# A change to a kernel

A Trainium2 kernel in raw Bass. Each change is traced through the code before it is run; then its result is given, and at the end why.

## The inputs

From the reference program:

~~~python
D_MODEL = 1024
BATCH = 1
SEQ = 512
DEPTH = 2
DEC_BATCH = 1
DEC_SEQ = 64
PAST_LEN = 256
CHUNK = 64
Q_BLOCK = 128
H_A = 8
HD_A = 64
W_A = H_A * HD_A
H_B = 8
HD_B = 64
W_B = H_B * HD_B
H_IDX = 8
D_IDX = 64
MAX_SELECT = 256
N_BUCKETS = 32
MAX_DISTANCE = 128
LN_EPS = 1e-5
ALPHA = (2 * DEPTH) ** 0.25
BETA = (8 * DEPTH) ** -0.25
SB_SCALE = HD_A ** -0.5
ATT_SCALE = HD_B ** -0.5
SPLIT_SIZES = (W_A, W_A, W_A, W_A, W_B, HD_B, HD_B, W_B, H_IDX * D_IDX, D_IDX, H_IDX, D_MODEL, D_MODEL)
D_IN = 4 * W_A + 2 * W_B + 2 * HD_B + H_IDX * D_IDX + D_IDX + H_IDX + 2 * D_MODEL
kernel_name = 'stickbreak_dsa_hybrid_stream_step'
_drawn_inputs = setup_inputs
def setup_inputs(seed: int = 0) -> dict:
    key = jax.random.key(seed)
    ks = jax.random.split(key, 18)
    nrm = jax.random.normal
    f32 = jnp.float32
    col_scale = jnp.concatenate([jnp.full((n,), s, f32) for n, s in zip(
        SPLIT_SIZES, (1.0, 1.0, BETA, 1.0, 1.0, 1.0, BETA, 1.0, 1.0, 1.0, 1.0, 1.0, 1.0))])
    return {
        'x_prompt': nrm(ks[0], (BATCH, SEQ, D_MODEL), f32),
        'x_sample': nrm(ks[1], (DEC_BATCH, DEC_SEQ, D_MODEL), f32),
        'cache_sb_k': nrm(ks[2], (DEPTH, DEC_BATCH, PAST_LEN, H_A, HD_A), f32),
        'cache_sb_v': BETA * nrm(ks[3], (DEPTH, DEC_BATCH, PAST_LEN, H_A, HD_A), f32),
        'cache_dsa_k': nrm(ks[4], (DEPTH, DEC_BATCH, PAST_LEN, HD_B), f32),
        'cache_dsa_v': BETA * nrm(ks[5], (DEPTH, DEC_BATCH, PAST_LEN, HD_B), f32),
        'cache_idx_k': nrm(ks[6], (DEPTH, DEC_BATCH, PAST_LEN, D_IDX), f32),
        'ln_in_g': 1.0 + 0.02 * nrm(ks[7], (D_MODEL,), f32),
        'ln_in_b': 0.02 * nrm(ks[8], (D_MODEL,), f32),
        'w_in': nrm(ks[9], (DEPTH, D_MODEL, D_IN), f32) * (D_MODEL ** -0.5) * col_scale,
        'b_in': 0.02 * nrm(ks[10], (DEPTH, D_IN), f32),
        'w_proj_a': nrm(ks[11], (DEPTH, W_A, D_MODEL), f32) * (W_A ** -0.5),
        'w_proj_b': nrm(ks[12], (DEPTH, W_B, D_MODEL), f32) * (W_B ** -0.5),
        'w_out': nrm(ks[13], (DEPTH, D_MODEL, D_MODEL), f32) * (D_MODEL ** -0.5) * BETA,
        'ln_g': 1.0 + 0.02 * nrm(ks[14], (DEPTH, D_MODEL), f32),
        'ln_b': 0.02 * nrm(ks[15], (DEPTH, D_MODEL), f32),
        'rel_bias': 0.2 * nrm(ks[16], (N_BUCKETS, H_B), f32),
    }
def setup_inputs(seed=0):
    import zlib
    import numpy as np
    out = dict(_drawn_inputs(seed))
    spreads = {}
    factors = {'cache_sb_k': 8.0,
     'cache_sb_v': 8.0,
     'cache_dsa_k': 5.506,
     'cache_dsa_v': 4.447,
     'cache_idx_k': 4.958,
     'ln_in_g': 2.79,
     'ln_in_b': 2.923,
     'w_proj_b': 3.886,
     'rel_bias': 8.0}
    for name, (base, spread) in spreads.items():
        noise = np.random.default_rng([zlib.crc32(name.encode()), seed]).standard_normal(out[name].shape)
        drawn = base * np.exp(spread * noise) if base else spread * noise
        out[name] = __import__('jax').numpy.asarray(drawn.astype(out[name].dtype))
    for name, factor in factors.items():
        out[name] = (out[name] * factor).astype(out[name].dtype)
    return out
~~~

## The kernel

This version passes the check below. Parts that the changes do not touch are left out, as marked.

~~~python
import numpy as np
import concourse.bass as bass
from concourse import mybir
from contextlib import ExitStack
D = 1024
DEPTH = 2
SEQ = 512
DEC = 64
PAST = 256
TOK = DEC + SEQ
KEYS = PAST + TOK
NH = 8
HD = 64
W = NH * HD
D_IN = 4 * W + 2 * W + 2 * HD + W + HD + NH + 2 * D
CHUNK = 64
ALPHA = (2 * DEPTH) ** 0.25
LN_EPS = 1e-5
SCALE = HD ** -0.5
N_BUCKETS = 32
MAX_DISTANCE = 128
K8 = D // 128
HALF = TOK // 2
PAIRS = NH // 2
NEG = -1.0e30
SP_CLAMP = 40.0
TAKEN = -3.4e38
BARRED = -3.3e38
TAKEN_BELOW = -3.35e38
SEL_PROMPT = min(256, SEQ // 4)
SEL_SAMPLE = min(256, (PAST + DEC) // 4)
REL = 384
C_QA, C_KA, C_VA, C_GA = 0, W, 2 * W, 3 * W
C_QB = 4 * W
C_KB = C_QB + W
C_GB = C_KB + 2 * HD
C_QI = C_GB + W
C_KI = C_QI + W
C_RA = C_KI + HD + NH
C_RB = C_RA + D
UNITS = ([("KI", 0)] + [("QI", m) for m in range(4)] + [("KV", 0)]
# ... lines 42 to 44 left out
NU = len(UNITS)
U = {x: n for n, x in enumerate(UNITS)}
N_WO = U[("WO", 0)]
N_G = U[("GB", 0)]
N_QA = U[("QA", 0)]
CHUNKS = ([("KI", 0, 1), ("QI", 0, 2), ("QI", 1, 2), ("KV", 0, 1)]
# ... lines 51 to 53 left out
NC = len(CHUNKS)
assert NC % 2 == 0 and NU % 2 == 0
FIRST_UNIT = [sum(c[2] for c in CHUNKS[:n]) for n in range(NC + 1)]
DMAS = [2 if c[0] == "PR" else 1 for c in CHUNKS]
SLOT_DMAS = [sum(DMAS[n] for n in range(s, NC, 2)) for s in range(2)]
CHUNK_OF = [n for n, c in enumerate(CHUNKS) for _ in range(c[2])]
def arrived_at(c):
    return sum(DMAS[n] for n in range(c % 2, c + 1, 2))
GROUP = []
for _k, _m in UNITS[:N_WO]:
    GROUP.append(GROUP[-1] + (2 if UNITS[len(GROUP) - 1][0] == "PR" else 1) if GROUP else 0)
NG = GROUP[-1] + 2
assert NG % 2 == 0
def groups_through(u):
    return GROUP[u] + (2 if UNITS[u][0] == "PR" else 1)
def act_evacs(u):
    return sum(1 for k, _ in UNITS[:u] if k not in ("PR", "GA", "GB"))
N_EV = act_evacs(N_WO)
BIAS_COL = {"QA": 0, "KA": 4, "VA": 8, "GA": 12, "QB": 16, "KV": 20, "GB": 21, "QI": 25, "KI": 29, "RA": 30, "RB": 38}
NBIAS = 46
TILES = [(0, DEC)] + [(DEC + 128 * i, 128) for i in range(4)]
PROMPT_I = [3, 2, 1]
IDX = [("p", i) for i in PROMPT_I] + [("s", 0)]
N_IDX = len(IDX)
BT_ORDER = IDX + [("p", 0)]
N_B = len(BT_ORDER) * NH
NBP = N_B // 2
P_SLOTS = 6
QA_GROUPS = [(n, ks) for n in range(8)
             for ks in (((0, 1, 2, 3), (4, 5, 6, 7)) if n in (0, 7) else ((0, 1, 2), (3, 4, 5), (6, 7)))]
QA_HALF_AT = {p: n for p, (n, ks) in enumerate(QA_GROUPS) if ks[-1] == 7}
def tile_of(kind, i):
    if kind == "s":
        return 0, 0, DEC, 0, PAST + DEC, 0, 0
    at = sum(128 * (j + 1) for j in range(i))
    return i + 1, DEC + 128 * i, 128, PAST + DEC, 128 * (i + 1), 320 + at - 128, 320 + at
N_SC = 320 + 256 + 384 + 512
N_MASK = 320 + 128 + 256 + 384 + 512
TR = [("KV", 0)] + [("KA", m) for m in range(4)] + [("VA", m) for m in range(4)]
TR_AFTER = {U[x] + (2 if x[0] == "KV" else 1): j for j, x in enumerate(TR)}
N_TR = len(TR)
RELUS = 5
A_CHUNKS = 3
NP = PAIRS * A_CHUNKS
A_LAG = 3
A_UNITS = 8
Y_ORDER = [4, 5, 6, 7, 0, 1, 2, 3]
A_TILES = ([(3, 0, 512)], [(2, 0, 384), (0, 384, 128)], [(1, 0, 256)])
A_WIDTH = (1024, 1024, 832)
A_ROWS = ([(0, 512), (512, 512)], [(0, 384), (384, 128), (512, 384), (896, 128)],
          [(0, 256), (256, 256), (512, PAST + DEC)])
HALVES_AT = {p: [p - 1] for p in range(A_LAG - 1, NP)} | {NP: [11, 12], NP + 1: [13, 14], NP + 2: [15]}
A_MASK_AT = (0, 128, 256)
S_HALF = (PAST + DEC) // 2
SS_KEYS = (128, 128, DEC)
def build(nc, A, outs):
    f32, f32r, bf16 = mybir.dt.float32, mybir.dt.float32r, mybir.dt.bfloat16
    ALU, ACT, AX = mybir.AluOpType, mybir.ActivationFunctionType, mybir.AxisListType
    (y_prompt, y_sample, sbk_p, sbv_p, dk_p, dv_p, ik_p, sbk_s, sbv_s, dk_s, dv_s, ik_s) = outs
    x_kept = nc.dram_tensor("x_kept", [128, 5 * D], f32, kind="Internal").ap()
    scratch = nc.dram_tensor("rel_bias_rows", [128, NH, REL], f32, kind="Internal").ap()
    ctx = ExitStack()
    with ctx:
        def sb(name, shape, dt):
            return ctx.enter_context(nc.sbuf_tensor(name, shape, dt))
        def sem(name):
            return ctx.enter_context(nc.semaphore(name))
# ... lines 121 to 126 left out
        qy = sb("qy", [128, 8, TOK], f32)
# ... lines 128 to 130 left out
        before = sb("before", [128, 640], bf16)
# ... lines 132 to 136 left out
        kv_nat = sb("kv_nat", [128, 7, 128], f32)
# ... lines 138 to 148 left out
        REGION = 19712
        with nc.sbuf_tensor("attn", [128, REGION], f32) as attn:
            pass
        with ExitStack() as layout:
            wo_hi = layout.enter_context(nc.sbuf_tensor("wo_hi", [128, 4, 1024], f32r))
            wo_lo = layout.enter_context(nc.sbuf_tensor("wo_lo", [128, 4, 1024], f32r))
# ... lines 155 to 158 left out
        sb("above_late", [128, REGION - 4 * 8 * TOK], f32)
        def view(at, *shape):
            n = int(np.prod(shape))
            assert at + n <= REGION, (at, n)
            v = attn[:, at:at + n]
            if len(shape) == 2:
                v = v.rearrange("p (a b) -> p a b", a=shape[0])
            if len(shape) == 3:
                v = v.rearrange("p (a b c) -> p a b c", a=shape[0], b=shape[1])
            return v
# ... lines 169 to 201 left out
        ps = ctx.enter_context(nc.psum_tensor("ps", [128, 8, 512], f32))
# ... lines 203 to 252 left out
        s_pv = sem("yb_done")
        s_yb = sem("yb_evacuated")
# ... lines 255 to 328 left out
        def sig_slot(kind, m):
            return (4 if (m // 2) % 2 else 0) + (2 if kind == "RB" else 0) + m % 2
        def y_row(i):
            return 4 + i if i < 4 else i - 4
        def y_head(act, L, i):
            if i == Y_ORDER[0]:
                act.wait_ge(s_va_st, L * 32 + 32)
            act.wait_ge(s_gate, L * 8 + Y_ORDER.index(i) + 1)
            nc.scalar.activation(late_y_hi[:, i, :], qy[:, y_row(i), :],
                                 mybir.ActivationFunctionType.Copy).then_inc(s_yhi, 1)
# ... lines 339 to 343 left out
            def weights(c, L):
                sp.wait_ge(s_lo, L * NU + 1 + (FIRST_UNIT[c - 1] if c >= 2 else 0))
                for dst, src in w_chunk(c, L):
                    sp.dma_start(dst, src).then_inc(s_arr[c % 2], 16)
# ... lines 348 to 385 left out
        def _(pe):
# ... lines 387 to 391 left out
            def rel_rows(h0):
                if h0 == 0:
                    pe.wait_ge(s_relw, NH)
                    pe.wait_ge(s_trev, 1)
                else:
                    pe.wait_ge(s_relc, h0)
                for h in range(h0, h0 + 4):
                    mm(ps[:, 4 + h % 4, 0:REL], rel_wide[0:N_BUCKETS, h, :], onehot[0:N_BUCKETS, :],
                       start=True, stop=True).then_inc(s_relp, 1)
# ... lines 401 to 414 left out
            for L in range(DEPTH):
                def wait_evacuated(g):
                    if g >= 2:
                        u = max(n for n in range(N_WO) if GROUP[n] <= g - 2)
                        if UNITS[u][0] == "PR":
                            pe.wait_ge(s_mul, L * 16 + 2 * UNITS[u][1] + g - 2 - GROUP[u] + 1)
                        else:
                            pe.wait_ge(s_ev, L * N_EV + act_evacs(u) + (UNITS[u][0] not in ("GA", "GB")))
                def product(g, stationary, moving, rows_out):
                    n = len(stationary)
                    for half in range(2):
                        out = ps[0:rows_out, 2 * (g % 2) + half, 0:HALF]
                        for k in range(n):
                            (ah, al), (bh, bl) = stationary[k], moving[k]
                            for i, (a, b) in enumerate(((ah, bh), (ah, bl), (al, bh))):
                                last = mm(out, a, b[:, HALF * half:HALF * (half + 1)],
                                          start=(k == 0 and i == 0), stop=(k == n - 1 and i == 2))
                    last.then_inc(s_grp, 1)
# ... lines 433 to 496 left out
                def index_scores(s):
                    ti, h = divmod(s, NH)
                    tt, t0, n, k0, nk, _, _ = tile_of(*IDX[ti])
                    if s >= 4:
                        pe.wait_ge(s_relu, L * NH * N_IDX + s - 2)
                    for hh in range(2):
                        p = slice(64 * hh, 64 * hh + 64)
                        mm(ps[0:n, 4 + (s + hh) % 4, 0:nk], qy[p, h // 2, t0:t0 + n], ki2[p, hh, k0:k0 + nk],
                           start=True, stop=True).then_inc(s_is, 1)
# ... lines 506 to 524 left out
                def to_token_major(j):
                    kind, m = TR[j]
                    pe.wait_ge(s_ev, L * N_EV + act_evacs(U[TR[j]]) + 1)
                    if j >= 2:
                        pe.wait_ge(s_trev, L * N_TR + j - 1)
                    src = {"KV": tmp_T[:, 1, :], "KA": kT_a[:, m, PAST:KEYS], "VA": tmp_T[:, m % 2, :]}[kind]
                    for t in range(5):
                        t0 = TILES[t][0]
                        b = 4 + 2 * (j % 2) + t // 4
                        last = nc.tensor.transpose(ps[:, b, 128 * (t % 4):128 * (t % 4) + 128],
                                                   src[:, t0:t0 + 128], ident)
                    last.then_inc(s_tr, 1)
# ... lines 537 to 546 left out
                pe.wait_ge(s_dup, L * 64 + 64)
                def logits(p):
                    ti, m = divmod(p, PAIRS)
                    tt, t0, n, k0, nk, _, _ = tile_of(*BT_ORDER[ti])
                    if p >= 2:
                        pe.wait_ge(s_rm, L * N_B + 2 * p - 2)
                    for hh in range(2):
                        half = slice(64 * hh, 64 * hh + 64)
                        mm(ps[0:n, (2 * p + hh) % 4, 0:nk], qy[half, 4 + m, t0:t0 + n], kb2[half, hh, k0:k0 + nk],
                           start=True, stop=True).then_inc(s_lg, 1)
                def transpose_probs(s):
                    ti, h = divmod(s, NH)
                    _, _, n, _, nk, _, _ = tile_of(*BT_ORDER[ti])
                    pe.wait_ge(s_pn, L * N_B + s + 1)
                    if s >= 2:
                        pe.wait_ge(s_ptev, L * N_B + s - 1)
                    for b in range((nk + 127) // 128):
                        kn = min(128, nk - 128 * b)
                        last = nc.tensor.transpose(ps[0:kn, 4 + s % 2, n * b:n * b + n],
                                                   prob[0:n, s % P_SLOTS, 128 * b:128 * b + kn], ident[0:n, 0:n])
                    last.then_inc(s_pt, 1)
                def weigh_values(p):
                    ti, m = divmod(p, PAIRS)
                    kind, i = BT_ORDER[ti]
                    _, _, n, _, nk, _, _ = tile_of(kind, i)
                    pe.wait_ge(s_ptev, L * N_B + 2 * p + 2)
                    if p >= 1:
                        pe.wait_ge(s_yb, L * NBP + p)
                    nb = (nk + 127) // 128
                    for b in range(nb):
                        kn = min(128, nk - 128 * b)
                        tile = {0: 5, 1: 6, 2: 0}[b] if kind == "s" else b + 1
                        for hh in range(2):
                            last = mm(ps[64 * hh:64 * hh + 64, 6, 0:n], kv_nat[0:kn, tile, HD:2 * HD],
                                      prob_T[0:kn, (2 * p + hh) % 4, n * b:n * b + n],
                                      start=(b == 0), stop=(b == nb - 1))
                    last.then_inc(s_pv, 1)
                def qa_group(n, ks):
                    u = N_QA + n // 2
                    if ks[0] == 0:
                        if n % 2 == 0:
                            pe.wait_ge(s_lo, L * NU + u + 2)
                            if n == 0:
                                pe.wait_ge(s_trev, L * N_TR + N_TR - 1)
                            else:
                                pe.wait_ge(s_ev, L * N_EV + act_evacs(u))
                        else:
                            pe.wait_ge(s_qhev, L * PAIRS + n // 2 + 1)
                    _, hi, lo = unit_views(u)
                    cols = slice(HALF * (n % 2), HALF * (n % 2) + HALF)
                    for k in ks:
                        for i, (a, b) in enumerate(((hi, xT_hi), (hi, xT_lo), (lo, xT_hi))):
                            last = mm(ps[:, 7, 0:HALF], a[:, k, :], b[:, k, cols],
                                      start=(k == 0 and i == 0), stop=(k == 7 and i == 2))
                    if ks[-1] == 7:
                        last.then_inc(s_grp if n % 2 else s_qh, 1)
                def stick_z(p):
                    m, c = divmod(p, A_CHUNKS)
                    if c == 0:
                        pe.wait_ge(s_ev, L * N_EV + act_evacs(N_QA + m) + 1)
                    if p == 0:
                        pe.wait_ge(s_rm, L * N_B + N_B - 2)
                    else:
                        pe.wait_ge(s_zm, L * NP + p)
                    if c == 2:
                        for n in range(2):
                            mm(ps[:, n, 256:256 + S_HALF], q_s[:, m, :, :],
                                      kT_a[:, m, S_HALF * n:S_HALF * n + S_HALF], start=True, stop=True)
                    for i, at, nk in A_TILES[c]:
                        for hh in range(2):
                            half = slice(64 * hh, 64 * hh + 64)
                            last = mm(ps[:, hh, at:at + nk], q_a[half, m, 128 * i:128 * i + 128],
                                      kT_a[half, m, PAST + DEC:PAST + DEC + nk], start=True, stop=True)
                    last.then_inc(s_z, 1)
                def stick_transpose(p):
                    c = p % A_CHUNKS
                    a = z_slot[p % 3]
                    pe.wait_ge(s_aw, L * NP + p + 1)
                    if p == 0:
                        pe.wait_ge(s_rm, L * N_B + N_B)
                    else:
                        pe.wait_ge(s_wt, L * NP + p)
                    for hh in range(2):
                        for i, at, nk in A_TILES[c]:
                            for b in range(i + 1):
                                src = (256 if c == 2 else 512) * hh + at + 128 * b
                                bank, dst = (2, src) if c == 2 else (2 + hh, at + 128 * b)
                                last = nc.tensor.transpose(ps[:, bank, dst:dst + 128], a[:, src:src + 128], ident)
                    if c == 2:
                        for b, kn in enumerate(SS_KEYS):
                            last = nc.tensor.transpose(ps[0:kn, 3, 128 * b:128 * b + 128],
                                                       a[:, 512 + 128 * b:512 + 128 * b + kn], ident)
                    last.then_inc(s_at, 1)
                def stick_values(p):
                    m, c = divmod(p, A_CHUNKS)
                    wt = wt_slot[p % 2]
                    pe.wait_ge(s_wt, L * NP + p + 1)
                    if p == 0:
                        pe.wait_ge(s_yb, L * NBP + NBP)
                        pe.wait_ge(s_ev, L * N_EV + act_evacs(N_G))
                    elif c == 0:
                        pe.wait_ge(s_ya, L * 2 * PAIRS + 2 * m)
                    for i, at, nk in A_TILES[c]:
                        for b in range(i + 1):
                            for hh in range(2):
                                w = wt[:, 0, 256 * hh + 128 * b:256 * hh + 128 * b + 128] if c == 2 else \
                                    wt[:, hh, at + 128 * b:at + 128 * b + 128]
                                last = mm(ps[64 * hh:64 * hh + 64, 6, 128 * i:128 * i + 128],
                                          v_a[:, b + 1, 128 * m + 64 * hh:128 * m + 64 * hh + 64], w,
                                          start=(c == 0 and b == 0), stop=(b == i), skip_group_check=True)
                    if c == 2:
                        for b, kn in enumerate(SS_KEYS):
                            for hh in range(2):
                                last = mm(ps[64 * hh:64 * hh + 64, 7, 0:DEC],
                                          v_a[0:kn, (5, 6, 0)[b], 128 * m + 64 * hh:128 * m + 64 * hh + 64],
                                          wt[0:kn, 1, 128 * b + DEC * hh:128 * b + DEC * hh + DEC],
                                          start=(b == 0), stop=(b == 2), skip_group_check=True)
                    last.then_inc(s_av, 1)
                def dense_half(n):
                    u = N_G + n // 2
                    if n % 2 == 0:
                        pe.wait_ge(s_lo, L * NU + u + 2)
                    if n >= 2:
                        pe.wait_ge(s_gh, L * 16 + n - 1)
                    else:
                        pe.wait_ge(s_ptev, L * N_B + N_B)
                    _, hi, lo = unit_views(u)
                    cols = slice(HALF * (n % 2), HALF * (n % 2) + HALF)
                    for k in range(8):
                        for i, (a, b) in enumerate(((hi, xT_hi), (hi, xT_lo), (lo, xT_hi))):
                            last = mm(ps[:, 4 + n % 2, 0:HALF], a[:, k, :], b[:, k, cols],
                                      start=(k == 0 and i == 0), stop=(k == 7 and i == 2))
                    last.then_inc(s_grp if n % 2 else s_gd, 1)
                pe.wait_ge(s_ev, L * N_EV + act_evacs(N_QA))
                for p in range(NBP + 2):
                    if p < NBP:
                        logits(p)
                    else:
                        stick_z(p - NBP)
                    if p >= 4:
                        weigh_values(p - 4)
                    if p == 2:
                        pe.wait_ge(s_trev, L * N_TR + N_TR)
                    if p >= 2:
                        transpose_probs(2 * p - 4)
                        transpose_probs(2 * p - 3)
                    if p < len(QA_GROUPS):
                        qa_group(*QA_GROUPS[p])
                stick_z(2)
                weigh_values(NBP - 2)
                dense_half(0)
                dense_half(1)
                for p in range(A_LAG, NP + A_LAG):
                    if p < NP:
                        stick_z(p)
                    if p == A_LAG:
                        weigh_values(NBP - 1)
                    else:
                        stick_values(p - A_LAG - 1)
                    stick_transpose(p - A_LAG)
                    for n in HALVES_AT[p]:
                        dense_half(n)
                stick_values(NP - 1)
                for u in range(N_G + A_UNITS, N_WO):
                    dense(u)
                def out_products(u, t, bank, first, last_k):
                    t0, nt = TILES[t]
                    _, hi, lo = unit_views(u)
                    q = (u - N_WO) % 4
                    for k in range(2):
                        for i, (a, b) in enumerate(((late_m_hi, hi), (late_m_hi, lo), (late_m_lo, hi))):
                            last = mm(ps[0:nt, bank, :], a[:, 2 * q + k, t0:t0 + nt], b[:, k, :],
                                      start=(first and k == 0 and i == 0), stop=(last_k and k == 1 and i == 2),
                                      skip_group_check=True)
                    return last
                for q in range(4):
                    pe.wait_ge(s_lo, L * NU + N_WO + q + 2)
                    pe.wait_ge(s_mlo, L * 8 + 2 * q + 2)
                    for t in range(5):
                        if q == 0 and t == 4:
                            pe.wait_ge(s_mul, L * 16 + 15)
                        last = out_products(N_WO + q, t, (4, 5, 6, 7, 0)[t], q == 0, q == 3)
# ... lines 729 to 745 left out
        def _(act):
# ... lines 747 to 790 left out
            for L in range(DEPTH):
                def head(u):
                    head_of(L, u)
                def evacuate(u):
# ... lines 795 to 801 left out
                    def put(dst, func=ACT.Identity, b=None, scale=1.0, s=src):
                        return act_f(dst.rearrange("p (a n) -> p a n", a=2), s, func,
                                     bias=bias[0:rows_in, col:col + 1] if b is None else b, scale=scale)
# ... lines 805 to 827 left out
                    last.then_inc(s_ev, 1)
                def qa_half(n):
                    m = n // 2
                    if n % 2 == 0:
                        act.wait_ge(s_qh, L * PAIRS + m + 1)
                        if m == 0:
                            act.wait_ge(s_zero, L * 2 + 2)
                        for hh in range(2):
                            p = slice(64 * hh, 64 * hh + 64)
                            act_f(q_s[p, m, hh, :], ps[p, 7, 0:DEC], ACT.Identity, bias=bias_q[p, m:m + 1], scale=SCALE)
                        act_f(q_a[:, m, 0:HALF - DEC], ps[:, 7, DEC:HALF], ACT.Identity, bias=bias_q[:, m:m + 1],
                              scale=SCALE).then_inc(s_qhev, 1)
                    else:
                        u = N_QA + m
                        act.wait_ge(s_grp, L * NG + groups_through(u))
                        act_f(q_a[:, m, HALF - DEC:SEQ], ps[:, 7, 0:HALF], ACT.Identity, bias=bias_q[:, m:m + 1],
                              scale=SCALE).then_inc(s_ev, 1)
                        head(u + 2)
# ... lines 846 to 906 left out
                token_major(N_TR - 1)
                def exp_row(s):
                    ti, h = divmod(s, NH)
                    _, _, n, _, nk, _, _ = tile_of(*BT_ORDER[ti])
                    act.wait_ge(s_rm, L * N_B + s + 1)
                    if s >= P_SLOTS:
                        act.wait_ge(s_ri, L * NBP + (s - P_SLOTS) // 2 + 1)
                    c = slice(s % P_SLOTS, s % P_SLOTS + 1)
                    act_f(prob[0:n, s % P_SLOTS, 0:nk], prob[0:n, s % P_SLOTS, 0:nk], ACT.Exp, bias=row_min[0:n, c],
                          scale=-1.0, accum_out=row_sum[0:n, c]).then_inc(s_ex, 1)
                def move_probs(s):
                    ti, h = divmod(s, NH)
                    _, _, n, _, nk, _, _ = tile_of(*BT_ORDER[ti])
                    act.wait_ge(s_pt, L * N_B + s + 1)
                    if s >= 4:
                        act.wait_ge(s_pv, L * NBP + (s - 4) // 2 + 1)
                    full = nk // 128
                    last = act_f(prob_T[:, s % 4, 0:n * full], ps[:, 4 + s % 2, 0:n * full], ACT.Copy)
                    if nk % 128:
                        last = act_f(prob_T[0:nk % 128, s % 4, n * full:n * full + n],
                                     ps[0:nk % 128, 4 + s % 2, n * full:n * full + n], ACT.Copy)
                    last.then_inc(s_ptev, 1)
                act.preload_act_table_set("natural_log_exp_and_others")
                def log_term(p):
                    w = A_WIDTH[p % A_CHUNKS]
                    x = sp_slot[p % 3][:, 0:w]
                    act.wait_ge(s_min, L * NP + p + 1)
                    act_f(x, x, ACT.Exp).then_inc(s_e, 1)
                    act.wait_ge(s_e, L * NP + p + 1)
                    act_f(x, x, ACT.Ln, bias=one_eps[:, 0:1]).then_inc(s_ln, 1)
                    act.wait_ge(s_zm, L * NP + p + 1)
                    if p >= 1:
                        act.wait_ge(s_sum, L * NP + p)
                    act_f(past_clamp[:, 0:w], z_slot[p % 3][:, 0:w], ACT.Relu, bias=one_eps[:, 2:3]).then_inc(s_past_clamp, 1)
                for p in range(NBP + 2):
                    if p < NBP:
                        exp_row(2 * p)
                    if p >= 2:
                        move_probs(2 * p - 4)
                    if p < NBP:
                        exp_row(2 * p + 1)
                    if p >= 2:
                        move_probs(2 * p - 3)
                    if p == NBP + 1:
                        log_term(0)
                    if p in QA_HALF_AT:
                        qa_half(QA_HALF_AT[p])
                def weights(p):
                    act.wait_ge(s_lw, L * NP + p + 1)
                    x = z_slot[p % 3][:, 0:A_WIDTH[p % A_CHUNKS]]
                    act_f(x, x, ACT.Exp).then_inc(s_aw, 1)
                def move_weights(p):
                    act.wait_ge(s_at, L * NP + p + 1)
                    if p >= 2:
                        act.wait_ge(s_av, L * NP + p - 1)
                    wt = wt_slot[p % 2]
                    if p % A_CHUNKS == 2:
                        act_f(wt[0:DEC, 1, 256:384], ps[0:DEC, 3, 256:384], ACT.Copy)
                        flat = wt.rearrange("p a n -> p (a n)")
                        act_f(flat[:, 0:768], ps[:, 2:4, :].rearrange("p a n -> p (a n)")[:, 0:768],
                              ACT.Copy).then_inc(s_wt, 1)
                    else:
                        act_f(wt, ps[:, 2:4, :], ACT.Copy).then_inc(s_wt, 1)
                log_term(1)
                weights(0)
                log_term(2)
                head(N_G + 2)
                for p in range(A_LAG, NP + A_LAG):
                    move_weights(p - A_LAG)
                    if p < NP + 2:
# ... lines 977 to 982 left out
                def silu(i):
                    n = Y_ORDER.index(i)
                    act.wait_ge(s_gh, L * 16 + 2 * n + 2)
                    act_f(gate[:, i, :], gate[:, i, :], ACT.Silu).then_inc(s_silu, 1)
# ... lines 987 to 997 left out
                for u in range(N_G + A_UNITS + 3, N_WO):
# ... lines 999 to 1002 left out
                    if kind == "PR":
                        act.wait_ge(s_pr, L * 8 + m + 1)
                        act_f(late_m_hi[:, m, :], qy[:, sig_slot("RA", m), :], ACT.Copy).then_inc(s_mhi, 1)
                act.wait_ge(s_spare, L + 1)
                act_f(spare[:, 0:1], one_eps[:, 1:2], ACT.Sqrt).then_inc(s_spare, 1)
# ... lines 1008 to 1011 left out
        def _(dve):
# ... lines 1013 to 1033 left out
            def x_rest(L, t):
                t0, n = TILES[t]
                for kk in range(2):
                    i = 2 * t + kk
                    dve.wait_ge(s_xhi, L * 10 + i + 1)
                    hi = xT_hi[:, 4 * kk:4 * kk + 4, t0:t0 + n].bitcast(f32)
                    v.tensor_tensor(xT_lo[:, 4 * kk:4 * kk + 4, t0:t0 + n],
                                    ps[:, 4 + i % 4, 0:4 * n].rearrange("p (k n) -> p k n", k=4), hi,
                                    ALU.subtract).then_inc(s_xlo, 1)
# ... lines 1043 to 1053 left out
            for L in range(DEPTH):
# ... lines 1055 to 1074 left out
                N_TOP = 2 * (3 * (SEL_PROMPT // 8) + SEL_SAMPLE // 8) + 3
                def accumulate(ti):
                    kind, i = IDX[ti]
                    tt, _, n, _, nk, sc, _ = tile_of(kind, i)
# ... lines 1079 to 1108 left out
                assert n_top == N_TOP
                def masked_logits(s):
                    ti, h = divmod(s, NH)
                    _, _, n, _, nk, _, _ = tile_of(*BT_ORDER[ti])
                    dve.wait_ge(s_lg, L * N_B + s + 1)
                    if s >= P_SLOTS:
                        dve.wait_ge(s_pt, L * N_B + s - P_SLOTS + 1)
                    dve.wait_ge(s_mb, L * N_B + s + 1)
                    c = s % P_SLOTS
                    v.tensor_tensor_reduce(out=prob[0:n, c, 0:nk], in0=ps[0:n, s % 4, 0:nk],
                                           in1=mask_bias[0:n, s % 2, 0:nk], scale=1.0, scalar=-TAKEN,
                                           op0=ALU.add, op1=ALU.min,
                                           accum_out=row_min[0:n, c:c + 1]).then_inc(s_rm, 1)
                def normalise(p):
                    ti, m = divmod(p, PAIRS)
                    _, _, n, _, nk, _, _ = tile_of(*BT_ORDER[ti])
                    c = 2 * p % P_SLOTS
                    dve.wait_ge(s_ex, L * N_B + 2 * p + 2)
                    if 2 * p >= P_SLOTS:
                        dve.wait_ge(s_pn, L * N_B + 2 * p - P_SLOTS + 2)
                    v.reciprocal(row_inv[0:n, c:c + 2], row_sum[0:n, c:c + 2]).then_inc(s_ri, 1)
                    dve.wait_ge(s_ri, L * NBP + p + 1)
                    for hh in range(2):
                        x = prob[0:n, c + hh, 0:nk]
                        v.tensor_scalar(x, x, row_inv[0:n, c + hh:c + hh + 1], None, ALU.mult).then_inc(s_pn, 1)
                def yb_out(p):
                    ti, m = divmod(p, PAIRS)
                    _, t0, n, _, _, _, _ = tile_of(*BT_ORDER[ti])
                    dve.wait_ge(s_pv, L * NBP + p + 1)
                    v.tensor_copy(qy[:, m, t0:t0 + n], ps[:, 6, 0:n]).then_inc(s_yb, 1)
                def for_both(a):
                    return bass.AP(a.tensor, a.offset, [list(a.ap[0]), [0, 2], list(a.ap[1])])
                late_s = before_s[:, :].rearrange("p (a k) -> p a k", a=2)
                def mask_z(p):
                    c = p % A_CHUNKS
                    x = z_slot[p % 3]
                    dve.wait_ge(s_z, L * NP + p + 1)
                    if p >= 3:
                        dve.wait_ge(s_lw, L * NP + p - 2)
                    elif p:
                        dve.wait_ge(s_pt, L * N_B + N_B)
                    n = 256 if c == 2 else 512
                    late = for_both(before[:, A_MASK_AT[c]:A_MASK_AT[c] + n])
                    def both(a):
                        return a[:, 0:2 * n].rearrange("p (a k) -> p a k", a=2)
                    def sample(a):
                        return a[:, 512:512 + 2 * S_HALF].rearrange("p (a k) -> p a k", a=2)
                    if c == 2:
                        v.scalar_tensor_tensor(sample(sp_slot[p % 3]), ps[:, 0:2, 256:256 + S_HALF], SP_CLAMP, late_s,
                                               ALU.min, ALU.add)
                    v.scalar_tensor_tensor(both(sp_slot[p % 3]), ps[:, 0:2, 0:n], SP_CLAMP, late, ALU.min,
                                           ALU.add).then_inc(s_min, 1)
                    if p >= 3:
                        dve.wait_ge(s_at, L * NP + p - 2)
                    if c == 2:
                        v.tensor_tensor(sample(x), ps[:, 0:2, 256:256 + S_HALF], late_s, ALU.add)
                    v.tensor_tensor(both(x), ps[:, 0:2, 0:n], late, ALU.add).then_inc(s_zm, 1)
                def sum_later(p):
                    dve.wait_ge(s_ln, L * NP + p + 1)
                    dve.wait_ge(s_past_clamp, L * NP + p + 1)
                    def from_last(a):
                        return bass.AP(a.tensor, a.offset + a.shape[1] - 1, [list(a.ap[0]), [-1, a.shape[1]]])
                    for at, n in A_ROWS[p % A_CHUNKS]:
                        log = from_last(sp_slot[p % 3][:, at:at + n])
                        last = v.tensor_tensor_scan(log, log, from_last(past_clamp[:, at:at + n]), 0.0, ALU.add, ALU.add)
                    last.then_inc(s_sum, 1)
                def gate_half(n):
                    kind, m = UNITS[N_G + n // 2]
                    i = m if kind == "GA" else 4 + m
                    col = BIAS_COL[kind] + m
                    if n % 2:
                        dve.wait_ge(s_grp, L * NG + groups_through(N_G + n // 2))
                    else:
                        dve.wait_ge(s_gd, L * 8 + n // 2 + 1)
                    if n == 0:
                        dve.wait_ge(s_kept, L * 16 + 16)
                        dve.wait_ge(s_biasq, L * 3 + 3)
                    v.tensor_scalar(gate[:, i, HALF * (n % 2):HALF * (n % 2) + HALF], ps[:, 4 + n % 2, 0:HALF],
                                    bias[:, col:col + 1], None, ALU.add).then_inc(s_gh, 1)
                def ya_out(m):
                    dve.wait_ge(s_av, L * NP + A_CHUNKS * m + A_CHUNKS)
                    v.tensor_copy(qy[:, 4 + m, 0:DEC], ps[:, 7, 0:DEC]).then_inc(s_ya, 1)
                    v.tensor_copy(qy[:, 4 + m, DEC:TOK], ps[:, 6, :]).then_inc(s_ya, 1)
                for p in range(NBP):
                    masked_logits(2 * p)
                    if p >= 4:
                        yb_out(p - 4)
                    masked_logits(2 * p + 1)
                    if p >= 1:
                        normalise(p - 1)
                yb_out(NBP - 4)
                normalise(NBP - 1)
                mask_z(0)
                yb_out(NBP - 3)
                mask_z(1)
                sum_later(0)
                mask_z(2)
                yb_out(NBP - 2)
                sum_later(1)
                gate_half(0)
                for p in range(A_LAG, NP + A_LAG + 1):
                    if p < NP:
                        mask_z(p)
                    if p == A_LAG:
                        yb_out(NBP - 1)
                    for n in HALVES_AT[p - 1]:
                        gate_half(n)
                    if p > A_LAG and (p - A_LAG) % A_CHUNKS == 0:
                        ya_out((p - A_LAG) // A_CHUNKS - 1)
                    if p <= NP:
                        sum_later(p - 1)
                dve.wait_ge(s_ya, L * 2 * PAIRS + 2 * PAIRS)
                for n, i in enumerate(Y_ORDER):
                    dve.wait_ge(s_silu, L * A_UNITS + n + 1)
                    y = qy[:, y_row(i), :]
                    v.tensor_tensor(y, y, gate[:, i, :], ALU.mult).then_inc(s_gate, 1)
                for m in range(8):
                    u = U[("PR", m)]
                    dve.wait_ge(s_ev, L * N_EV + act_evacs(u))
                    for i, kind in enumerate(("RA", "RB")):
                        g = GROUP[u] + i
                        dve.wait_ge(s_grp, L * NG + g + 1)
                        sg = qy[:, sig_slot(kind, m), :].rearrange("p (a n) -> p a n", a=2)
                        v.tensor_tensor(sg, sg, ps[:, 2 * (g % 2):2 * (g % 2) + 2, 0:HALF], ALU.mult).then_inc(s_mul, 1)
                    dve.wait_ge(s_mul, L * 16 + 2 * m + 2)
                    a, b = qy[:, sig_slot("RA", m), :], qy[:, sig_slot("RB", m), :]
                    v.tensor_tensor(a, a, b, ALU.add).then_inc(s_pr, 1)
                dve.wait_ge(s_back, L * 16 + 16)
                def residual(j, t):
                    nt = TILES[t][1]
                    n = 5 * j + t
                    dve.wait_ge(s_wo, L * 10 + n + 1)
                    xs = x_nat[0:nt, t, 512 * j:512 * j + 512]
                    bank = ((4, 5, 6, 7, 0), (1, 2, 3, 1, 2))[j][t]
                    v.scalar_tensor_tensor(xs, xs, ALPHA, ps[0:nt, bank, :], ALU.mult, ALU.add).then_inc(s_res, 1)
                    dve.wait_ge(s_res, L * 10 + n + 1)
                    v.bn_stats(stats[:, t, 6 * j:6 * j + 6], x_nat[:, t, 512 * j:512 * j + 512]).then_inc(s_bnst, 1)
# ... lines 1246 to 1255 left out
        def _(pool):
            g = nc.gpsimd
            pool.sem_inc(s_lo, 1)
            for L in range(DEPTH):
                def rest(u):
                    pool.wait_ge(s_hi, L * NU + u + 1)
                    src, hi, lo = unit_views(u)
                    g.tensor_tensor(lo, src, hi.bitcast(f32), ALU.subtract).then_inc(s_lo, 1)
# ... lines 1264 to 1267 left out
                LS = slice(L, L + 1)
# ... lines 1269 to 1278 left out
                def duplicate(unit, slot, dst):
                    pool.wait_ge(s_ev, L * N_EV + act_evacs(unit) + 1)
                    for hh in range(2):
                        g.dma_start(dst[64 * hh:64 * hh + 64, hh, PAST:KEYS], tmp_T[0:64, slot, :]).then_inc(s_dup, 16)
# ... lines 1283 to 1285 left out
                pool.wait_ge(s_kinev, L + 1)
                g.dma_start(ik_s[LS, 0].rearrange("o t d -> (o t) d"), ki_nat[0:DEC, 0, 0:HD]).then_inc(s_ki_st, 16)
                g.dma_start(ik_p[LS, 0].rearrange("o (t p) d -> p (o t) d", p=128), ki_nat[:, 1:5, 0:HD]).then_inc(s_ki_st, 16)
                def store(j):
                    pool.wait_ge(s_trev, L * N_TR + j + 1)
                    kind, m = TR[j]
                    if kind == "KV":
                        for c, (o_s, o_p) in enumerate(((dk_s, dk_p), (dv_s, dv_p))):
                            g.dma_start(o_s[LS, 0].rearrange("o t d -> (o t) d"),
                                        kv_nat[0:DEC, 0, HD * c:HD * c + HD]).then_inc(s_kv_st, 16)
                            g.dma_start(o_p[LS, 0].rearrange("o (t p) d -> p (o t) d", p=128),
                                        kv_nat[:, 1:5, HD * c:HD * c + HD]).then_inc(s_kv_st, 16)
                    elif kind == "KA":
                        s = stage[:, m % 2, :].rearrange("p (t n) -> p t n", t=5)
# ... lines 1300 to 1307 left out
                def masked_bias(s):
                    ti, h = divmod(s, NH)
                    kind, i = BT_ORDER[ti]
                    _, _, n, _, nk, _, mk = tile_of(kind, i)
                    pool.wait_ge(s_mask, L * N_IDX + min(ti + 1, N_IDX))
                    if s >= 2:
                        pool.wait_ge(s_rm, L * N_B + s - 1)
# ... lines 1315 to 1340 left out
                def log_weight(p):
                    w = A_WIDTH[p % A_CHUNKS]
                    pool.wait_ge(s_sum, L * NP + p + 1)
                    z = z_slot[p % 3][:, 0:w]
                    g.tensor_tensor(z, z, sp_slot[p % 3][:, 0:w], ALU.subtract).then_inc(s_lw, 1)
# ... lines 1346 to 1353 left out
                def y_rest(i):
                    pool.wait_ge(s_yhi, L * 8 + Y_ORDER.index(i) + 1)
                    g.tensor_tensor(late_y_lo[:, i, :], qy[:, y_row(i), :], late_y_hi[:, i, :].bitcast(f32),
                                    ALU.subtract).then_inc(s_ylo, 1)
# ... lines 1358 to 1395 left out
INS = ["x_prompt", "x_sample", "cache_sb_k", "cache_sb_v", "cache_dsa_k", "cache_dsa_v", "cache_idx_k",
       "ln_in_g", "ln_in_b", "w_in", "b_in", "w_proj_a", "w_proj_b", "w_out", "ln_g", "ln_b", "rel_bias"]
OUTS = [(1, SEQ, D), (1, DEC, D),
        (DEPTH, 1, SEQ, NH, HD), (DEPTH, 1, SEQ, NH, HD), (DEPTH, 1, SEQ, HD), (DEPTH, 1, SEQ, HD), (DEPTH, 1, SEQ, HD),
        (DEPTH, 1, DEC, NH, HD), (DEPTH, 1, DEC, NH, HD), (DEPTH, 1, DEC, HD), (DEPTH, 1, DEC, HD), (DEPTH, 1, DEC, HD)]
def kernel(**inputs):
# ... lines 1402 to 1406 left out
    for name, a in given.items():
        arrays[f"in_{name}"] = a
        A[name] = nc.dram_tensor(f"in_{name}", a.shape, mybir.dt.from_np(a.dtype), kind="ExternalInput").ap()
    outs = [nc.dram_tensor(f"out_{i}", s, mybir.dt.float32, kind="ExternalOutput").ap() for i, s in enumerate(OUTS)]
# ... lines 1411 to 1414 left out
~~~

## The check

Each version is built for the chip and then run in the instruction-level simulator with its race detector on. The run must end, and the outputs must be finite and agree with the reference within bounds. A version can fail by a data race, a semaphore race, a deadlock, NaN or inf, wrong values, a read of memory that it has not written, or a refusal by the build. The simulator fills memory that was never written with NaN and refuses most reads of bytes that still belong to an earlier tile.

## Change 1, to the kernel above

~~~diff
--- before.py
+++ after.py
@@ -570,14 +570,15 @@
                     kind, i = BT_ORDER[ti]
                     _, _, n, _, nk, _, _ = tile_of(kind, i)
                     pe.wait_ge(s_ptev, L * N_B + 2 * p + 2)
-                    if p >= 1:
-                        pe.wait_ge(s_yb, L * NBP + p)
+                    if p >= 2 and p % 2 == 0:
+                        pe.wait_ge(s_yb, L * NBP // 2 + p // 2)
+                    at = 128 * (p % 2)
                     nb = (nk + 127) // 128
                     for b in range(nb):
                         kn = min(128, nk - 128 * b)
                         tile = {0: 5, 1: 6, 2: 0}[b] if kind == "s" else b + 1
                         for hh in range(2):
-                            last = mm(ps[64 * hh:64 * hh + 64, 6, 0:n], kv_nat[0:kn, tile, HD:2 * HD],
+                            last = mm(ps[64 * hh:64 * hh + 64, 6, at:at + n], kv_nat[0:kn, tile, HD:2 * HD],
                                       prob_T[0:kn, (2 * p + hh) % 4, n * b:n * b + n],
                                       start=(b == 0), stop=(b == nb - 1))
                     last.then_inc(s_pv, 1)
@@ -642,7 +643,7 @@
                     wt = wt_slot[p % 2]
                     pe.wait_ge(s_wt, L * NP + p + 1)
                     if p == 0:
-                        pe.wait_ge(s_yb, L * NBP + NBP)
+                        pe.wait_ge(s_yb, L * NBP // 2 + NBP // 2)
                         pe.wait_ge(s_ev, L * N_EV + act_evacs(N_G))
                     elif c == 0:
                         pe.wait_ge(s_ya, L * 2 * PAIRS + 2 * m)
@@ -678,30 +679,32 @@
                                       start=(k == 0 and i == 0), stop=(k == 7 and i == 2))
                     last.then_inc(s_grp if n % 2 else s_gd, 1)
                 pe.wait_ge(s_ev, L * N_EV + act_evacs(N_QA))
-                for p in range(NBP + 2):
-                    if p < NBP:
-                        logits(p)
+                for r in range(NBP // 2 + 1):
+                    if r < NBP // 2:
+                        logits(2 * r)
+                        logits(2 * r + 1)
                     else:
-                        stick_z(p - NBP)
-                    if p >= 4:
-                        weigh_values(p - 4)
-                    if p == 2:
+                        stick_z(0)
+                    for p in (2 * r, 2 * r + 1):
+                        if r >= 2:
+                            weigh_values(p - 4)
+                    if r == 1:
                         pe.wait_ge(s_trev, L * N_TR + N_TR)
-                    if p >= 2:
-                        transpose_probs(2 * p - 4)
-                        transpose_probs(2 * p - 3)
-                    if p < len(QA_GROUPS):
+                    for p in (2 * r, 2 * r + 1):
+                        if r >= 1:
+                            transpose_probs(2 * p - 4)
+                            transpose_probs(2 * p - 3)
                         qa_group(*QA_GROUPS[p])
+                stick_z(1)
+                weigh_values(NBP - 2)
+                weigh_values(NBP - 1)
+                dense_half(0)
                 stick_z(2)
-                weigh_values(NBP - 2)
-                dense_half(0)
                 dense_half(1)
                 for p in range(A_LAG, NP + A_LAG):
                     if p < NP:
                         stick_z(p)
-                    if p == A_LAG:
-                        weigh_values(NBP - 1)
-                    else:
+                    if p > A_LAG:
                         stick_values(p - A_LAG - 1)
                     stick_transpose(p - A_LAG)
                     for n in HALVES_AT[p]:
@@ -938,19 +941,17 @@
                     if p >= 1:
                         act.wait_ge(s_sum, L * NP + p)
                     act_f(past_clamp[:, 0:w], z_slot[p % 3][:, 0:w], ACT.Relu, bias=one_eps[:, 2:3]).then_inc(s_past_clamp, 1)
-                for p in range(NBP + 2):
-                    if p < NBP:
-                        exp_row(2 * p)
-                    if p >= 2:
-                        move_probs(2 * p - 4)
-                    if p < NBP:
-                        exp_row(2 * p + 1)
-                    if p >= 2:
-                        move_probs(2 * p - 3)
-                    if p == NBP + 1:
-                        log_term(0)
-                    if p in QA_HALF_AT:
-                        qa_half(QA_HALF_AT[p])
+                for r in range(NBP // 2 + 1):
+                    for p in (2 * r, 2 * r + 1):
+                        if p < NBP:
+                            exp_row(2 * p)
+                            exp_row(2 * p + 1)
+                        if r >= 1:
+                            move_probs(2 * p - 4)
+                            move_probs(2 * p - 3)
+                        if p in QA_HALF_AT:
+                            qa_half(QA_HALF_AT[p])
+                log_term(0)
                 def weights(p):
                     act.wait_ge(s_lw, L * NP + p + 1)
                     x = z_slot[p % 3][:, 0:A_WIDTH[p % A_CHUNKS]]
@@ -1131,11 +1132,12 @@
                     for hh in range(2):
                         x = prob[0:n, c + hh, 0:nk]
                         v.tensor_scalar(x, x, row_inv[0:n, c + hh:c + hh + 1], None, ALU.mult).then_inc(s_pn, 1)
-                def yb_out(p):
-                    ti, m = divmod(p, PAIRS)
+                def yb_out(r):
+                    ti, m = divmod(2 * r, PAIRS)
                     _, t0, n, _, _, _, _ = tile_of(*BT_ORDER[ti])
-                    dve.wait_ge(s_pv, L * NBP + p + 1)
-                    v.tensor_copy(qy[:, m, t0:t0 + n], ps[:, 6, 0:n]).then_inc(s_yb, 1)
+                    dve.wait_ge(s_pv, L * NBP + 2 * r + 2)
+                    v.tensor_copy(qy[:, m:m + 2, t0:t0 + n],
+                                  ps[:, 6, 0:256].rearrange("p (a n) -> p a n", a=2)[:, :, 0:n]).then_inc(s_yb, 1)
                 def for_both(a):
                     return bass.AP(a.tensor, a.offset, [list(a.ap[0]), [0, 2], list(a.ap[1])])
                 late_s = before_s[:, :].rearrange("p (a k) -> p a k", a=2)
@@ -1189,28 +1191,26 @@
                     dve.wait_ge(s_av, L * NP + A_CHUNKS * m + A_CHUNKS)
                     v.tensor_copy(qy[:, 4 + m, 0:DEC], ps[:, 7, 0:DEC]).then_inc(s_ya, 1)
                     v.tensor_copy(qy[:, 4 + m, DEC:TOK], ps[:, 6, :]).then_inc(s_ya, 1)
-                for p in range(NBP):
-                    masked_logits(2 * p)
-                    if p >= 4:
-                        yb_out(p - 4)
-                    masked_logits(2 * p + 1)
-                    if p >= 1:
-                        normalise(p - 1)
-                yb_out(NBP - 4)
-                normalise(NBP - 1)
+                for r in range(NBP // 2):
+                    masked_logits(4 * r)
+                    masked_logits(4 * r + 1)
+                    if r >= 2:
+                        yb_out(r - 2)
+                    masked_logits(4 * r + 2)
+                    masked_logits(4 * r + 3)
+                    normalise(2 * r)
+                    normalise(2 * r + 1)
                 mask_z(0)
-                yb_out(NBP - 3)
+                yb_out(NBP // 2 - 2)
                 mask_z(1)
                 sum_later(0)
+                yb_out(NBP // 2 - 1)
                 mask_z(2)
-                yb_out(NBP - 2)
+                gate_half(0)
                 sum_later(1)
-                gate_half(0)
                 for p in range(A_LAG, NP + A_LAG + 1):
                     if p < NP:
                         mask_z(p)
-                    if p == A_LAG:
-                        yb_out(NBP - 1)
                     for n in HALVES_AT[p - 1]:
                         gate_half(n)
                     if p > A_LAG and (p - A_LAG) % A_CHUNKS == 0:
~~~

### Trace

1. The hunks in order. Constants: N_IDX = 4, BT_ORDER has 5 entries, N_B = 40, NBP = 20, P_SLOTS = 6, len(QA_GROUPS) = 2·2 + 6·3 = 22.
 - weigh_values: the s_yb wait happens only for even p ≥ 2, at value `L*NBP//2 + p//2`. The output moves to bank 6, columns `at:at+n`, with at = 128·(p%2).
 - stick_values: the s_yb wait at p == 0 becomes `L*10 + 10`.
 - PE main loop: 11 rounds r, two logits per round, then two weigh_values, then transposes and qa_group per p. The tail becomes stick_z(1), weigh_values(18), weigh_values(19), dense_half(0), stick_z(2), dense_half(1). Touches banks 0-7, s_lg, s_rm, s_pn, s_ptev, s_pt, s_pv.
 - ACT loop: per p, both exp_row, then both move_probs, then qa_half. log_term(0) moves after the loop. Touches s_rm, s_ri, s_ex, s_pt, s_pv.
 - yb_out(r): waits s_pv ≥ 2r+2, copies two head pairs' columns from bank 6 into `qy[:, m:m+2, ...]`, one s_yb per round.
 - DVE loop: four masked_logits per round, yb_out(r-2), normalise(2r), normalise(2r+1). The tail is reordered. Touches s_lg, s_pt, s_mb, s_rm, s_ex, s_ri, s_pn.

2. Counts. s_yb now rises 10 times per layer (r = 0..7 in the loop, 8 and 9 in the tail). `L * NBP // 2` parses as (20L)//2 = 10L, which matches. qa_group runs p = 0..21, all 22 entries. weigh_values runs p-4 for r = 2..10, that is 0..17, plus 18 and 19. transpose_probs and move_probs cover s = 0..39. exp_row covers 0..39. No total disagrees with its waits.

3. Bank 6 with two groups. weigh_values(0) writes columns 0:n with `start=(b == 0)`; weigh_values(1) then starts in columns 128:128+n of the same bank. The Trainium skill, PSUM — Partial Sum Buffer, states that a first matmul clears the written-bits of the bank, not the data, and that matmuls complete in program order. Group 0 has ended before group 1 begins, so its sums stay. yb_out(r) waits `s_pv ≥ 2r+2`, after both groups. weigh_values(2r+2) waits `s_yb ≥ r+1`, and the odd one follows it on PE. 2r and 2r+1 share ti because PAIRS = 4, with m in {0, 2}. This access is ordered.

4. Do the three new loops make progress together? The waits, for L = 0:
 - logits(p), p ≥ 2: `s_rm ≥ 2p-2`.
 - masked_logits(s): `s_lg ≥ s+1`; for s ≥ 6, `dve.wait_ge(s_pt, L * N_B + s - P_SLOTS + 1)`; `s_mb ≥ s+1`.
 - exp_row(s): `s_rm ≥ s+1`; for s ≥ 6, `s_ri ≥ (s-6)//2+1`.
 - normalise(p): `s_ex ≥ 2p+2`.
 - transpose_probs(s): `s_pn ≥ s+1`; for s ≥ 2, `s_ptev ≥ s-1`.
 - move_probs(s): `s_pt ≥ s+1`; for s ≥ 4, `s_pv ≥ (s-4)//2+1`.

5. Round 0. PE issues logits(0), logits(1) (s_lg = 4), qa_group 0 and 1. DVE runs masked_logits(0..3) (s_rm = 4). ACT runs exp_row(0..3) (s_ex = 4) and qa_half(0), since QA_HALF_AT maps p = 1 to half 0. DVE runs normalise(0), normalise(1): s_ri = 2, s_pn = 4.

6. Round 1. PE: logits(2) needs s_rm ≥ 2, logits(3) needs s_rm ≥ 4, both met; s_lg = 8. Then p = 2: transpose_probs(0), (1) need s_pn ≥ 1, 2, giving s_pt = 2. DVE: masked_logits(4), (5) pass; masked_logits(6), (7) need s_pt ≥ 1, 2, met; s_rm = 8. ACT p = 2: exp_row(4), (5), move_probs(0), (1), s_ptev = 2. PE p = 3: transpose_probs(2), (3) need s_ptev ≥ 1, 2 and s_pn ≥ 3, 4; s_pt = 4. ACT p = 3: exp_row(6), (7) need s_ri ≥ 1; move_probs(2), (3) give s_ptev = 4. DVE: normalise(2), (3) give s_ri = 4, s_pn = 8. The round completes.

7. Round 2. PE: logits(4) needs s_rm ≥ 6, logits(5) needs s_rm ≥ 8, met; s_lg = 12. weigh_values(0) needs s_ptev ≥ 2 and weigh_values(1) s_ptev ≥ 4, met; s_pv = 2. p = 4: transpose_probs(4), (5) need s_pn ≥ 5, 6 and s_ptev ≥ 3, 4; s_pt = 6. DVE: masked_logits(8), (9) need s_pt ≥ 3, 4; yb_out(0) needs s_pv ≥ 2; masked_logits(10), (11) need s_pt ≥ 5, 6. ACT p = 4: exp_row(8), (9) need s_ri ≥ 2; move_probs(4), (5) need s_pv ≥ 1; s_ptev = 6. PE p = 5: transposes 6, 7. ACT p = 5: move_probs(6), (7) need s_pv ≥ 2. The pattern repeats; qa_half(n) always follows its qa_group at the same p, and qa_group's s_qhev and s_ev waits refer to halves from earlier p. The main loop does not lock.

8. Last round, r = 10. PE: stick_z(0) needs s_rm ≥ 38, met after DVE round 9. weigh_values(16) needs s_ptev ≥ 34 and s_yb ≥ 8 (yb_out(7) in DVE round 9). Transposes 36..39 need s_pn = 40 from normalise(18), (19); s_pt = 40. DVE tail: mask_z(0) gives s_min = s_zm = 1; yb_out(8) needs s_pv ≥ 18, met. PE stick_z(1) needs s_zm ≥ 1. mask_z(1) needs s_z ≥ 2, s_pt ≥ 40. ACT log_term(0) follows the loop; sum_later(0) follows. weigh_values(18) needs s_ptev ≥ 38, s_yb ≥ 9; (19) needs s_ptev = 40. yb_out(9) passes. dense_half(0) needs s_lo for unit N_G, as at its old place. stick_z(2) needs s_zm ≥ 2. mask_z(2), gate_half(0) (s_gd ≥ 1), then sum_later(1) after log_term(1). No cycle appears.

9. Does removing the stagger unorder a buffer? Banks s%4: logits(p) overwrites banks read by masked_logits(2p-4), (2p-3), covered by `s_rm ≥ 2p-2`. prob slot s%6: masked_logits(s) waits for transpose s-6. row_min: masked_logits(s) rewrites the column exp_row(s-6) read; ordered through s_pt ← s_pn ← s_ex. row_inv and row_sum keep their waits. prob_T slot s%4: move_probs(s) waits weigh_values((s-4)//2).

10. mask_z(0) writes sp_slot[0] and z_slot[0] and has no s_pt wait (`elif p:`), while p = 1, 2 wait `s_pt ≥ N_B`, which suggests aliasing with prob. Before, PE had finished transposes 0..35 only as well: stick_z(0) stood at p = 20 ahead of transposes 36, 37. Now stick_z(0) completes after transpose 35 likewise. Ordering against move_probs: PE before stick_z(0) has waited s_ptev ≥ 34 in both versions. The views are in lines left out. mask_z(1) formerly followed stick_z(1) issued before weigh_values(17); now more has completed.

11. Could yb_out overwrite qy still read? It writes qy rows m, m+1 in 0..3, while logits read rows 4+m; no overlap. log_term(0) writing past_clamp later only adds order. mask_z(2) formerly followed weigh_values(17) through s_z; now it follows weigh_values(19). stick_values(0) waits s_yb ≥ 10 before reusing bank 6. dense_half(0) writes bank 4 after `s_ptev ≥ 40`, and bank 5 for dense_half(1) is covered by the same wait.

12. Does yb_out read unwritten PSUM? For the sample tile n = 64 it reads columns 0:64 and 128:192, both written over 128 partitions by hh = 0, 1. One PSUM input, fp32, a three-dimensional pattern inside one bank: legal for VectorE.

13. One difference at mask_z(0): formerly yb_out(16) preceded it on DVE, so weigh_values(0..16) were complete; now only weigh_values(0..15) are, and weigh_values(16) reads prob_T slots 0, 1 while mask_z(0) may write slot 0 buffers. Whether these alias depends on the views left out; the old code left weigh_values(17..19), covering all four prob_T slots, unordered against mask_z(0), so an alias there would already have raced.

14. Weighing. The printed waits close every traced loop and reuse. The riskiest new access is the paired use of bank 6, closed by `dve.wait_ge(s_pv, L * NBP + 2 * r + 2)` and `pe.wait_ge(s_yb, L * NBP // 2 + p // 2)`. Residual risk lies in the aliased views and masked_bias, left out. The forecast is a pass.

Verdict before the run: it passes the check (chance of passing: 80 in 100).

### Result

The version passed the check. It also gave the right result on a Trainium2 chip.

## Why change 1 passed

A near version failed with a data race:

~~~text
PsumBankConflict: PSUM bank conflict (core 0): DVE READ(ps) and the earlier PE WRITE(ps) both use PSUM bank 6, partitions 0-31, and nothing orders them: the earlier instruction is PE instruction #1092 and engine DVE is only synchronized with PE instructions through #1085.
Prior Instruction I-1448 :  PE Matmult out=[dt.float32@ps_set+3200:[[4096, 64], [1, 128]]] in=[dt.float32@attn_set+15616:[[19712, 128], [1, 128]], dt.float32@kv_nat_set+576:[[896, 128], [1, 64]]] start_tensor_calc=False stop_tensor_calc=True tile_size=(128, 64) tile_position=(0, 0) 
[cut]
~~~

From that version to this one (the hunks that bear on the fault; one other is left out):

~~~diff
--- before.py
+++ after.py
@@ -571,6 +571,6 @@
                     _, _, n, _, nk, _, _ = tile_of(kind, i)
                     pe.wait_ge(s_ptev, L * N_B + 2 * p + 2)
-                    if p >= 2:
-                        pe.wait_ge(s_yb, L * NBP + p - 1)
+                    if p >= 2 and p % 2 == 0:
+                        pe.wait_ge(s_yb, L * NBP // 2 + p // 2)
                     at = 128 * (p % 2)
                     nb = (nk + 127) // 128
@@ -1133,9 +1133,10 @@
                         x = prob[0:n, c + hh, 0:nk]
                         v.tensor_scalar(x, x, row_inv[0:n, c + hh:c + hh + 1], None, ALU.mult).then_inc(s_pn, 1)
-                def yb_out(p):
-                    ti, m = divmod(p, PAIRS)
+                def yb_out(r):
+                    ti, m = divmod(2 * r, PAIRS)
                     _, t0, n, _, _, _, _ = tile_of(*BT_ORDER[ti])
-                    dve.wait_ge(s_pv, L * NBP + p + 1)
-                    v.tensor_copy(qy[:, m, t0:t0 + n], ps[:, 6, 128 * (p % 2):128 * (p % 2) + n]).then_inc(s_yb, 1)
+                    dve.wait_ge(s_pv, L * NBP + 2 * r + 2)
+                    v.tensor_copy(qy[:, m:m + 2, t0:t0 + n],
+                                  ps[:, 6, 0:256].rearrange("p (a n) -> p a n", a=2)[:, :, 0:n]).then_inc(s_yb, 1)
                 def for_both(a):
                     return bass.AP(a.tensor, a.offset, [list(a.ap[0]), [0, 2], list(a.ap[1])])
@@ -1195,18 +1196,14 @@
                     masked_logits(4 * r + 1)
                     if r >= 2:
-                        yb_out(2 * r - 4)
+                        yb_out(r - 2)
                     masked_logits(4 * r + 2)
-                    if r >= 2:
-                        yb_out(2 * r - 3)
                     masked_logits(4 * r + 3)
                     normalise(2 * r)
                     normalise(2 * r + 1)
                 mask_z(0)
-                yb_out(NBP - 4)
-                yb_out(NBP - 3)
+                yb_out(NBP // 2 - 2)
                 mask_z(1)
                 sum_later(0)
-                yb_out(NBP - 2)
-                yb_out(NBP - 1)
+                yb_out(NBP // 2 - 1)
                 mask_z(2)
                 gate_half(0)
~~~

The riskiest place is bank 6, where two groups now sit side by side at `at = 128 * (p % 2)`. The Trainium skill, PSUM — Partial Sum Buffer, gives the rule: two engines on one bank and quadrant collide even at disjoint columns, so the guard goes by bank. The message likewise reports the conflict by bank and partitions (bank 6, partitions 0-31), not by columns.

The near version guarded by columns. Its `yb_out(0)` waited only for `s_pv ≥ 1` and read columns 0:128, while `weigh_values(1)`, with no `s_yb` wait below `p >= 2`, wrote columns 128:256. The named matmul fits: `ps_set+3200` is 6·512 + 128, an odd p; `kv_nat_set+576` is 4·128 + 64, tile 4, so b = 3, the last block. #1092 lies 7 after #1085, as b = 3, hh = 0 is the seventh matmul of its group. The pair is likely `yb_out(0)` and `weigh_values(1)`.

This version alternates ownership of the whole bank. `dve.wait_ge(s_pv, L * NBP + 2 * r + 2)` holds the single copy until both groups are complete. `pe.wait_ge(s_yb, L * NBP // 2 + p // 2)` holds the next even group until that copy is complete, and the odd group follows it on PE. The passing kernel had the same exclusion per group through `s_yb ≥ p`.

The trace in hindsight. Step 3 decided it: it closed bank 6 in both directions, with `s_pv ≥ 2r+2` before the copy and `s_yb ≥ r+1` before `weigh_values(2r+2)`. It argued from the written-bits and completion order and did not name the bank collision rule that the near version broke.

Step 13 is false in one claim: the old code did not leave `weigh_values(17..19)` unordered against `mask_z(0)`, because `stick_z(1)` stood ahead of them on PE and waited for `s_zm ≥ 1`, which the last instruction of `mask_z(0)` raises. Its conclusion for slots 0 and 1 of `prob_T` holds on other grounds: no printed wait in the old code ordered `move_probs(36)` and `move_probs(37)`, which write those slots, against `mask_z(0)`. 

Steps 10 and 13 rested on left-out views, step 10 guessing an alias with `prob` and step 13 arguing from the earlier code; the `s_mb` wait in step 4 depends on the partly left-out `masked_bias`. The pass with the race detector on settles these doubts for the check: no unordered access at `mask_z(0)` was reported and the regrouped loops ended.

To carry over. When a change puts two matmul groups into different columns of one PSUM bank on the same partitions, check that the evacuating engine waits for every group written to that bank, and that the next write to any column of it waits for the evacuation.
